# A change to a kernel

A Trainium2 kernel in raw Bass. Each change is traced through the code before it is run; then its result is given, and at the end why.

## The inputs

From the reference program:

~~~python
D_MODEL = 1024
BATCH = 1
SEQ = 256
DEPTH = 2
GRID_W = 64
CTX_LEN = 256
N_BRANCH = 4
BR_W = 512
A_HEADS = 4
A_DQK = 64
A_DV = 2 * A_DQK
A_QBLOCK = 128
ROPE_BASE = 10000.0
HY_W = BR_W
HY_ORDER = 2
HY_SHORT = 3
HY_BANDS = 16
HY_EMB = 1 + 2 * HY_BANDS
HY_HID = 64
HY_MIN_DECAY = math.log(1e-2) / 1.5
HY_MAX_DECAY = math.log(1e-2) / 0.3
FN_W = BR_W
FN_GROUPS = 4
DN_HEADS = 4
DN_DK = 128
DN_DV = 128
DN_SHORT = 3
DN_CHUNK = 64
D_FF = 4 * D_MODEL
EPS = 1e-6
OFF_AQ = 0
OFF_AK = OFF_AQ + A_HEADS * 2 * A_DQK
OFF_AV = OFF_AK + A_HEADS * 2 * A_DQK
OFF_HY = OFF_AV + A_HEADS * A_DV
OFF_FN = OFF_HY + (HY_ORDER + 1) * HY_W
OFF_DN = OFF_FN + FN_W
OFF_DZ = OFF_DN + DN_HEADS * (2 * DN_DK + DN_DV)
OFF_DA = OFF_DZ + DN_HEADS * DN_DV
OFF_DB = OFF_DA + 2 * DN_HEADS
N_IN = OFF_DB + 2 * DN_HEADS
kernel_name = 'hybrid_diffattn_hyena_fnet_gdn_dit'
F32 = jnp.float32
~~~

The reference program's inputs, by name, type and shape:

~~~text
x: float32 [1, 256, 1024]
c: float32 [1, 1024]
ctx: float32 [1, 256, 1024]
c_ctx: float32 [1024]
w_ada: float32 [2, 1024, 6144]
b_ada: float32 [2, 6144]
norm1: float32 [2, 1024]
norm2: float32 [2, 1024]
w_in: float32 [2, 1024, 5648]
attn_qk_gain: float32 [2, 2, 64]
attn_lambda: float32 [2, 4, 64]
attn_subln: float32 [2, 128]
hy_conv: float32 [2, 3, 1536]
hy_w1: float32 [2, 33, 64]
hy_b1: float32 [2, 64]
hy_freq: float32 [2, 2, 64]
hy_w2: float32 [2, 64, 64]
hy_b2: float32 [2, 64]
hy_w3: float32 [2, 64, 2048]
hy_bias: float32 [2, 2, 512]
dn_conv: float32 [2, 3, 1536]
dn_a_log: float32 [2, 2, 4]
dn_dt_bias: float32 [2, 2, 4]
dn_norm: float32 [2, 128]
w_gate: float32 [2, 4, 1024, 1024]
w_branch: float32 [2, 4, 512, 1024]
w_o: float32 [2, 1024, 1024]
w_mlp1: float32 [2, 1024, 4096]
w_mlp2: float32 [2, 4096, 1024]
~~~

## The kernel

This version passes the check below. Parts that the changes do not touch are left out, as marked.

~~~python
import math
from contextlib import ExitStack
import numpy as np
import concourse.bass as bass
from concourse import mybir
F32 = mybir.dt.float32
F32R = mybir.dt.float32r
ALU = mybir.AluOpType
ACT = mybir.ActivationFunctionType
AX = mybir.AxisListType.X
P = 128
D = 1024
# ... lines 13 to 16 left out
DEPTH = 2
# ... lines 18 to 29 left out
UNITS = 4
WORK = 4
# ... lines 32 to 34 left out
def constant_table():
# ... lines 36 to 49 left out
    put("ones", np.ones((P, P)))
# ... lines 51 to 62 left out
    put("one", np.ones((P, 1)))
# ... lines 64 to 96 left out
def build(nc, x, c, ctx, c_ctx, w_ada, b_ada, norm1, norm2, w_in, attn_qk_gain, attn_lambda, attn_subln,
# ... lines 98 to 100 left out
    with es:
# ... lines 102 to 105 left out
        tab = sb("tab", [P, table.shape[1]])
# ... lines 107 to 109 left out
        cols = sb("cols", [P, DEPTH, 2, P])
        mod = sb("mod", [P, DEPTH, MODS, 2])
        modrow = rows[:].rearrange("p a c -> p (a c)")
        rows_of = [rows, None]
        amp = sb("amp", [P, DEPTH, 2, KD, 2])
# ... lines 115 to 159 left out
        def const(name, rows_=P):
            a, n = TABLE[name]
            return tab[0:rows_, a:a + n]
        ident, ones = const("ident"), const("ones")
        gates_T = rstd[0:16, :]
        eps, one = const("eps"), const("one")
        psum = es.enter_context(nc.psum_tensor("psum", [P, 8, 512], F32))
        unit_bank = [psum[:, b, :] for b in range(UNITS)]
        work_bank = [psum[:, UNITS + b, :] for b in range(WORK)]
# ... lines 169 to 223 left out
        spectra = nc.dram_tensor("hy_spectra", (DEPTH, P, 2 * 5 * BR_W), F32).ap()
# ... lines 225 to 238 left out
        vm_banks = []
# ... lines 240 to 254 left out
        def reads_out(li, m):
            return li < DEPTH - 1 or m >= 2
# ... lines 257 to 259 left out
        def its_before(li, e):
            return 8 * li + (e if li < DEPTH - 1 else e - 4)
# ... lines 262 to 304 left out
        rows_loaded = [sem(f"rows_loaded{i}") for i in range(DEPTH)]
# ... lines 306 to 317 left out
        filled = sem("filled")
        work_free = [sem(f"work_free{b}") for b in range(WORK)]
        act_step, dve_step, pool_step = sem("act_step"), sem("dve_step"), sem("pool_step")
# ... lines 321 to 330 left out
        S = {n: sem(n) for n in names}
# ... lines 332 to 371 left out
        def toks(li):
            return slice(0, T) if li < DEPTH - 1 else slice(L, T)
        def tiles(li):
            return range(NT) if li < DEPTH - 1 else range(2, NT)
        def streams(li):
            return range(2) if li < DEPTH - 1 else range(1, 2)
# ... lines 378 to 413 left out
                first_unit[key, li] = at_unit
                at_unit += n
            at = tok_strip[key, li, j] = open_strip(key, by_rows(w_in[li], off)[j])
            if j == 3:
                for i in range(n):
                    tok_mark[key, li, i] = at_mark + i + 1
            at_mark += n if j == 3 else 1
            end_strip(at)
        def add_tokens(key, li, off):
            for j in range(4):
                add_token_strip(key, li, off, j)
        def add_dn_strip(li, t):
            nonlocal at_unit, at_mark
            s, kh = t // 2, t % 2
            if t == 0:
                first_strip["dn", li], first_unit["dn", li] = len(strips), at_unit
                at_unit += 12
            at = dn_strip[li, t] = open_strip("dn", by_columns(w_in[li], OFF_DN, 1536)[2 * DN_STRIPS[s] + kh])
            if kh:
                dn_mark[li, 2 * s], dn_mark[li, 2 * s + 1] = at_mark + 1, at_mark + 2
            at_mark += 1 + kh
            end_strip(at)
        FIRST_MODS = 2 * D // STRIP
        ATT_MODS = {3: 8, 7: 9, 11: 10, 15: 11}
        MERGE_CHUNK = 24
        def add_mods(li, groups, units=1):
            for g in groups:
                add(("mod", g), li, by_columns(w_ada[li], STRIP * g, STRIP), [1, units], units)
                if units == 0:
                    group_of[len(strips) - 1] = li, g
        add_mods(0, range(FIRST_MODS))
        for li in range(DEPTH):
            for t in range(12):
                add_dn_strip(li, t)
            add_tokens("dz", li, OFF_DZ)
            add_tokens("aq", li, OFF_AQ)
            add_tokens("ak", li, OFF_AK)
            add_tokens("av", li, OFF_AV)
            add_hy(li)
            add("fn", li, by_columns(w_in[li], OFF_FN, 512), [1, 2] * 2, 4)
            if li:
                at_unit, at_mark = at_unit + HEADS, at_mark + HEADS
            add("merge", li, [None] * 48, [1, 2, 1, 2, 2, 2] * 8, 64)
            add("wo", li, by_columns(w_o[li], 0, D), [1, 2] * 4, 8)
            for hf in range(2):
                add(("mlp1", hf), li, [None] * 16, [1, 2] * 8, 16)
                add(("mlp2", hf), li, [None] * 16, [2] * 16, 8)
        def wanted(n):
            k = split_no[n]
            return n if k is None or k < RING else opened_by_end[split_strips[k - RING]] + 0.5
        load_order = sorted(range(len(strips)), key=wanted)
        slot_no = [0] * len(strips)
        for at, n in enumerate(load_order):
            slot_no[n] = at
        def raw_of(n):
            return raw[:, slot_no[n] % RAW]
        def in_work_bank(li, g):
            return g >= FIRST_MODS
        def turned_in_unit(li, g):
            return FIRST_MODS * li + g + 1
        def turn_bank(li, g):
            return unit_bank[first_unit[("mod", g), li] % UNITS][:, STRIP:2 * STRIP]
        def mod_place(li, g):
            return g
        def strip_loop(key, li):
            s0, u0, m0 = first_strip[key, li], first_unit[key, li], first_mark[key, li]
            assert s0 % RAW == 0 and u0 % UNITS == 0 and split_no[s0] % RING == 0
            assert all(slot_no[n] == n for n in range(s0, s0 + 16))
            return s0, u0, m0
        block = es.enter_context(nc.Block())
        fill_at = {}
        @block.tensor
        def _(pe):
            n_fill = [0]
            n_unit = [0]
            n_strip = [0]
            def fill(key):
                n = n_fill[0]
                n_fill[0] += 1
                fill_at[key] = n
# ... lines 494 to 499 stand in the diff
                pe.wait_ge(S["lo_ready"], split_no[n] + 1)
                return whl[:, split_no[n] % RING]
            def plain_strip():
                n = n_strip[0]
                n_strip[0] += 1
                at = slot_no[n]
                pe.wait_ge(strip_loaded[at % RAW], 16 * (at // RAW + 1))
                return raw_of(n)
            def unit():
                n = n_unit[0]
                n_unit[0] += 1
                if n >= UNITS:
                    pe.wait_ge(unit_free[n % UNITS], n // UNITS)
                return unit_bank[n % UNITS]
            def mm(o_, a, b, start=True, stop=True):
                return nc.tensor.matmul(o_, a, b, start=start, stop=stop)
            def mm3(o_, a, b, first, last, shared=False):
                for i, (p_, q_) in enumerate(((0, 0), (1, 0), (0, 1))):
                    m = nc.tensor.matmul(o_, a(p_), b(q_), start=first and i == 0, stop=last and i == 2,
                                         skip_group_check=shared)
                return m
            def block_products(bank, w, cb, act, k0, kh, nk, tk):
                for k in range(KS):
                    m = mm3(bank[:, tk], lambda p_: w[:, p_, k, cb * P:(cb + 1) * P],
                            lambda q_: act(q_, k0 + k), kh + k == 0, kh == nk - 1 and k == KS - 1)
                return m
            def feature_strips(key, li, act, after=None, between=None, part_ready=None):
                assert first_strip[key, li] == n_strip[0] and first_unit[key, li] == n_unit[0]
                n_blocks = {"dn": 12, "wo": 8}[key]
                for s_ in range(n_blocks // 2):
                    banks = [unit(), unit()]
                    tk = toks(li) if key != "dn" else dn_toks(li, BLK[2 * s_])
                    for kh in range(2):
                        w = strip()
                        if part_ready and s_ == 0:
                            both_blocks(banks, w, act, kh, tk, part_ready)
                            if between:
                                between(2 * kh + 1)
                            continue
                        for cb in range(2):
                            m = block_products(banks[cb], w, cb, act(tk), KS * kh, kh, 2, tk)
                            if kh or cb:
                                m.then_inc(unit_done, 1)
                            if kh and after:
                                after(2 * s_ + cb)
                            if between:
                                between(4 * s_ + 2 * kh + cb)
            def both_blocks(banks, w, act, kh, tk, part_ready):
                for k in range(KS):
                    part_ready(KS * kh + k)
                    for cb in range(2):
                        m = mm3(banks[cb][:, tk], lambda p_: w[:, p_, k, cb * P:(cb + 1) * P],
                                lambda q_: act(tk)(q_, KS * kh + k), kh + k == 0, kh == 1 and k == KS - 1)
                        if k == KS - 1 and (kh or cb):
                            m.then_inc(unit_done, 1)
            def fn_piece(li, i):
                s_, kh, cb = i // 4, i // 2 % 2, i % 2
                if kh == 0 and cb == 0:
                    fn_banks[:] = [unit(), unit()]
                if cb == 0:
                    fn_w[0] = strip()
                m = block_products(fn_banks[cb], fn_w[0], cb, h_part(toks(li)), KS * kh, kh, 2, toks(li))
                if kh or cb:
                    m.then_inc(unit_done, 1)
            def h_part_ready(li, which):
                return lambda k: pe.wait_ge(S["h_ready"], KD * (2 * li + which) + k + 1)
            def h_part(tk):
                return lambda q_, k: hhl[:, q_, k, tk]
            token_banks = []
            def token_strip(key, li, j):
                tl = token_tiles(li, key)
                assert tok_strip[key, li, j] == n_strip[0]
                w = strip().rearrange("p q (k a) n -> p q k (a n)", k=2)
                if j == 0:
                    assert first_unit[key, li] == n_unit[0]
                    token_banks.clear()
                for i, m_ in enumerate(tl):
                    if j == 0:
                        token_banks.append(unit())
                    for k in range(2):
                        m = mm3(token_banks[i], lambda p_: hhl[:, p_, 2 * j + k, m_ * P:(m_ + 1) * P],
                                lambda q_: w[:, q_, k, :], j + k == 0, j == 3 and k == 1)
                    if j == 3 or m_ == NT - 1:
                        m.then_inc(unit_done, 1)
            def token_strips(key, li):
                for j in range(4):
                    token_strip(key, li, j)
            def mod_group(li, g):
                assert first_strip[("mod", g), li] == n_strip[0]
                bank = fill(("mg", li, g)) if in_work_bank(li, g) else unit()
                for kh in range(2):
                    w = plain_strip()
                    for k in range(KS):
                        m = mm(bank[32 * k:32 * k + 32, 0:STRIP], csil[:, KS * kh + k, :], w[:, k, :],
                               kh == 0, kh == 1)
                    m.then_inc(filled if kh and in_work_bank(li, g) else unit_done, 1)
                if 0 < mod_place(li, g) < FIRST_MODS:
                    mod_turn(li, g - 1)
            def mod_turn(li, g):
                pe.wait_ge(S["modrow_ready"], mod_place(li, g) + 1)
                b = fill(("mod", li, g)) if in_work_bank(li, g) else turn_bank(li, g)
                for i in range(2):
                    m = nc.tensor.transpose(b[:, i * P:(i + 1) * P], modrow[:, i * P:(i + 1) * P], ident)
                m.then_inc(filled if in_work_bank(li, g) else S["mod_turned"], 1)
            def turn(bank, src, ids=ident):
                for i, s in enumerate(src):
                    m = nc.tensor.transpose(bank[:, i * P:(i + 1) * P], s, ids)
                return m
            def filter_angles(i):
                if i == 0:
                    pe.wait_ge(hyf_loaded, FILTER_SMALL)
                    b = fill(("f1",))
                    mm(b[:, 0:L], f_w1[0:HY_EMB, :], f_feats[0:HY_EMB, :]).then_inc(filled, 1)
                else:
                    pe.wait_ge(S["hyf_sin"], 1)
                    b = fill(("f2",))
                    mm(b[:, 0:L], f_w2, f_s).then_inc(filled, 1)
            def filter_taps(li, n):
                half = slice(HY_HID * li, HY_HID * (li + 1))
                if li + n == 0:
                    pe.wait_ge(S["hyf_sin"], 2)
                    pe.wait_ge(hyt_loaded, FILTER_LARGE)
                for tt in range(2):
                    for dr in range(2):
                        b = fill(("f3", li, n, tt, dr))
                        mm(b, f_s[half, tt * P:(tt + 1) * P], f_w3[half, n, dr * 512:(dr + 1) * 512])\
                            .then_inc(filled, 1)
            def filter_scale(li, n):
                pe.wait_ge(S["hyf_taps"], 2 * li + n + 1)
                b = fill(("fs", li, n))
                for i in range(4):
                    m = mm(b, ones, f_z1[li][n][:, i, :], i == 0, i == 3)
                m.then_inc(filled, 1)
            def filter_spectrum(li, n):
                z = f_z0[li][n]
                for fc in range(4):
                    b = fill(("fk", li, n, fc))
                    for tt in range(2):
                        m = mm(b, f_dft[:, tt, fc * P:(fc + 1) * P], z[:, 2 * tt + fc // 2, :], tt == 0, tt == 1)
                    m.then_inc(filled, 1)
            def filter_nyquist(li, n):
                z = f_z0[li][n]
                b = fill(("fL", li, n))
                for tt in range(2):
                    m = mm(b, f_dft[:, tt, 2 * P:3 * P], z[:, 2 * tt, :], tt == 0, tt == 1)
                m.then_inc(filled, 1)
            def columns(li):
                pe.wait_ge(rows_loaded[li], ROWS_DONE[li])
                b = fill(("cols", li))
                nc.tensor.transpose(b[:, 0:100], rows_of[li][0:100, 0, :], ident[0:100, 0:100])
                n = 52 if li == 0 else 36
                nc.tensor.transpose(b[:, 128:128 + n], rows_of[li][0:n, 1, :], ident[0:n, 0:n]).then_inc(filled, 1)
# ... lines 652 to 658 stand in the diff
                    if g == 0:
                        filter_angles(1)
                    if g == 1:
                        pe.wait_ge(x_loaded, 32)
                        for k in range(KD):
                            b = fill(("x", k))
                            turn(b, [stage[:, m, k * P:(k + 1) * P] for m in range(NT)]).then_inc(filled, 1)
                        filter_taps(0, 0)
                    if g == 2:
                        filter_taps(0, 1)
                        columns(1)
                    if g == 4:
                        filter_scale(0, 0)
                    if g == 6:
                        filter_spectrum(0, 0)
                        filter_nyquist(0, 0)
                mod_turn(0, FIRST_MODS - 1)
                filter_scale(0, 1)
            def norm(li, which):
                tk = toks(li) if which else slice(0, T)
                n = 2 * li + which
                b = fill(("ms", li, which))
                pe.wait_ge(S["sq_summed"], n + 1)
                mm(b[:, tk], ones, tmp[:, 1, tk], True, False)
# ... lines 683 to 690 stand in the diff
                    b = fill(("gates", li))
                    for k in range(KD):
                        m = mm3(b[0:16, :], lambda p_: wab_hl[:, p_, k, :], lambda q_: hhl[:, q_, k, :],
                                k == 0, k == KD - 1)
                    m.then_inc(filled, 1)
                def gates_by_token():
                    pe.wait_ge(S["gates_turned"], li + 1)
                    b = fill(("dab", li))
                    for m_ in range(NT):
                        m = nc.tensor.transpose(b[:, 16 * m_:16 * m_ + 16], gates_T[:, m_ * P:(m_ + 1) * P],
                                                ident[0:16, 0:16])
                    m.then_inc(filled, 1)
                def sum_of_squares(p_):
                    pe.wait_ge(S["block_sq"], li * 4 + p_ - 3)
# ... lines 705 to 710 stand in the diff
                    for d in range(2):
                        mm(bt[:, :, 4 * d:4 * d + 4], const(f"tri{d}"), gv[:, :, 4 * d:4 * d + 4])
                    m = mm(b[:, 32:64], ones, small[:, 0:32])
                    m.then_inc(filled, 1)
                def by_token(blk):
                    pe.wait_ge(S["block_silu"], li * 12 + BLK.index(blk) + 1)
                    b = fill(("tok", li, blk))
                    turn(b, [qkvT[:, blk, m_ * P:(m_ + 1) * P] for m_ in range(NT)]).then_inc(filled, 1)
                def decay_row(e):
                    pe.wait_ge(S["g_split"], li + 1)
                    b = fill(("gcb", li, e))
                    m_, d = e // 2, e % 2
                    tri = tri_r[:, d, :]
                    for h in range(HEADS):
                        c0 = 8 * m_ + 4 * d + h
                        for p_ in range(2):
                            m = mm(b[:, h * P:(h + 1) * P], g_hl[:, p_, c0:c0 + 1].to_broadcast([P, P]), tri,
                                   p_ == 0, p_ == 1)
                    m.then_inc(filled, 1)
                def heads(b, a, r):
                    for h in range(HEADS):
                        m = mm(b[:, h * P:(h + 1) * P], a(h), r(h))
                    m.then_inc(filled, 1)
                def q_of(m_):
                    return lambda h: qkvT[:, h, m_ * P:(m_ + 1) * P]
                def k_of(m_):
                    return lambda h: qkvT[:, 4 + h, m_ * P:(m_ + 1) * P]
                def head_of(t):
                    return lambda h: t[:, h * P:(h + 1) * P]
                def key_products(m_):
                    pe.wait_ge(S["block_silu"], 12 * li + 4)
                    b = fill(("kk", li, m_))
                    heads(b, k_of(m_), k_of(m_))
                def query_products(m_):
                    pe.wait_ge(S["block_normed"], 4 * li + 4)
                    b = fill(("kq", li, m_))
                    heads(b, k_of(m_), q_of(m_))
                def decay_turned(e):
                    pe.wait_ge(S["decay_ready"], 8 * li + e + 1)
                    u = unit_of(e)
                    turn(fill(("dIT", li, e)), [head_of(dnI[:, u, :])(h) for h in range(HEADS)]).then_inc(filled, 1)
                def between(chunk):
                    if li == 0:
                        if chunk == 7:
                            gates()
                        if chunk == 4:
                            filter_nyquist(0, 1)
                        if chunk in (4, 12):
                            filter_taps(1, chunk // 12)
                        if chunk in (8, 16):
                            filter_scale(1, chunk // 16)
                        if chunk in (10, 18):
                            filter_spectrum(1, chunk // 18)
                            filter_nyquist(1, chunk // 18)
                        if chunk == 11:
                            gates_by_token()
                        if 16 <= chunk < 20:
                            by_token(chunk - 12)
                        if chunk >= 20:
                            sum_of_squares(chunk - 16)
                        if chunk == 20:
                            decay_sums()
                        return
                    if chunk == 3:
                        gates()
                    if chunk == 5:
                        gates_by_token()
                    if chunk in (9, 10):
                        by_token(chunk - 5)
                    if chunk == 10:
                        decay_sums()
                    if chunk in (11, 12):
                        by_token(chunk - 5)
                    if chunk == 13:
                        decay_row(0)
                        decay_row(1)
                    if chunk == 14:
                        key_products(0)
                    if chunk in (15, 16, 17):
                        decay_row(2 * chunk - 28)
# ... lines 791 to 856 left out
                def plain_products():
                    b = fill(("V64", li))
                    for st in range(4):
                        for h in range(HEADS):
                            i = HEADS * st + h
                            for d in range(2):
                                _, hi, lo = pairs(d)[d]
# ... lines 864 to 1070 left out
            def hyena(li):
                pieces = iter(range(8))
                def fn(n):
                    for _ in range(n):
# ... lines 1075 to 1117 left out
                                   fn_u_[:, g, s * L + tt * P:s * L + (tt + 1) * P], fch)
                        m.then_inc(unit_done if li else filled, 1)
            def fnet(li, gs):
                for s in streams(li):
                    for g in gs:
                        pe.wait_ge(S["fn_v"], fnn(li, s, g) + 1)
                        b = fill(("fy", li, s, g))
                        if li == 0:
                            for w in range(2):
                                for tt in range(2):
                                    m = mm(b[:, w * L:w * L + HALF], fn_vs[li][s][:, g, tt, w * P:(w + 1) * P],
                                           ftok[:, tt, w * L:w * L + HALF], tt == 0, tt == 1)
                            m.then_inc(filled, 1)
                            continue
                        for i_, (tt, w) in enumerate(((0, 0), (0, 1), (1, 0), (1, 1))):
                            m = mm(b[:, 0:L], fn_vs[li][s][:, g, tt, w * P:(w + 1) * P],
                                   ftok[:, tt, w * L:(w + 1) * L], i_ == 0, i_ == 3)
                        m.then_inc(filled, 1)
            def merge(li):
                tk = toks(li)
                s0, u0, m0 = strip_loop("merge", li)
                assert s0 == n_strip[0] and u0 == n_unit[0]
                n_strip[0] += 48
                n_unit[0] += 64
                def branch(n, mods=False):
                    for i in range(12):
                        jj, j = i // 6, i % 6
                        w = whl[:, i % RING]
                        if mods and i in (7, 11):
                            um_sum(n, i // 8)
                        if mods and i == 9:
                            um_turn(n, 0)
                        pe.wait_ge(S["lo_ready"], split_no[s0 + i] + 1 + n * 12)
                        if j < 4:
                            for cb in range(2):
                                g = j // 2 * 2 + cb
                                if j % 2 == 0:
                                    pe.wait_ge(unit_free[g], (u0 + 8 * jj) // UNITS + n * 4)
                                m = block_products(unit_bank[g], w, cb, h_part(tk), KS * (j % 2), j % 2, 2, tk)
                                if j % 2 or cb:
                                    m.then_inc(unit_done, 1)
                        else:
                            if i == 4:
                                pe.wait_ge(S["ysplit"], N_BRANCH * li + 1 + n)
                            for cb in range(2):
                                g = 2 * (j - 4) + cb
                                pe.wait_ge(unit_free[g], (u0 + 8 * jj) // UNITS + 1 + n * 4)
                                block_products(unit_bank[g], w, cb, lambda q_, k: y_hl[:, q_, k, tk], 0, 0, 1, tk)\
                                    .then_inc(unit_done, 1)
                    if mods:
                        um_turn(n, 1)
                if li == 0:
                    um_banks[:] = [work_bank[(n_fill[0] + a) % WORK] for a in (1, 2)]
                    with pe.Fori(0, N_BRANCH - 1) as n:
                        branch(n, mods=True)
                    branch(N_BRANCH - 1)
                else:
                    with pe.Fori(0, N_BRANCH) as n:
                        branch(n)
            def um_sum(n, jj):
                for r in range(2):
                    pe.wait_ge(um_step[r], 8 + 8 * (jj + 1) + n * 16)
                    for q in range(4):
                        m = mm(um_banks[0][32 * q:32 * q + 32, r * P:(r + 1) * P], ones[:, 0:32],
                               um_acc[:, r, q * P:(q + 1) * P])
                m.then_inc(S["vm_summed"], 1)
            def um_turn(n, jj):
                pe.wait_ge(S["vm_copied"], jj + 1 + n * 2)
                pe.wait_ge(S["vm_cols"], jj + 1 + n * 2)
                for r in range(2):
                    m = nc.tensor.transpose(um_banks[1][:, r * P:(r + 1) * P], um_row[:, r * P:(r + 1) * P], ident)
                m.then_inc(S["vm_turned"], 1)
            def tail(li):
                tk = toks(li)
                feature_strips("wo", li, lambda tk: lambda q_, k: acc_hl[:, q_, k, tk],
                               part_ready=lambda k: pe.wait_ge(S["acc_split"], KD * li + k + 1))
                norm(li, 1)
                for hf in range(2):
                    s0, u0, m0 = strip_loop(("mlp1", hf), li)
                    assert s0 == n_strip[0] and u0 == n_unit[0]
# ... lines 1198 to 1204 stand in the diff
                                pe.wait_ge(unit_free[2 * e + cb], u0 // UNITS + i)
                            for kh in range(2):
                                if li == 0 and e and kh:
                                    vm_sum(8 * hf, i)
                                pe.wait_ge(S["lo_ready"], split_no[s0 + 2 * e + kh] + 1 + i * 4)
                                if e == 0 and hf == 0:
                                    both_blocks(unit_bank, whl[:, kh], h_part, kh, tk, h_part_ready(li, 1))
                                    continue
                                for cb in range(2):
                                    m = block_products(unit_bank[2 * e + cb], whl[:, kh], cb, h_part(tk), KS * kh,
                                                       kh, 2, tk)
                                    if kh or cb:
                                        m.then_inc(unit_done, 1)
                        if li == 0:
                            vm_turn(8 * hf, i)
                    s0, u0, m0 = strip_loop(("mlp2", hf), li)
                    assert s0 == n_strip[0] and u0 == n_unit[0]
                    n_strip[0] += 16
                    n_unit[0] += 8
                    with pe.Fori(0, 2) as i:
                        for e in range(2):
                            for cb in range(2):
                                pe.wait_ge(unit_free[2 * e + cb], u0 // UNITS + i)
                            for kc in range(4):
                                if e == 0:
                                    for cb in range(2):
                                        pe.wait_ge(mlp_ready[cb], 1 + 8 * (2 * li + hf) + 2 * (kc + 1))
                                if li == 0 and kc == 3:
                                    vm_sum(8 * hf + 4 + e, i * 2)
                                pe.wait_ge(S["lo_ready"], split_no[s0 + 4 * e + kc] + 1 + i * 8)
                                for cb in range(2):
                                    block_products(unit_bank[2 * e + cb], whl[:, kc % RING], cb,
                                                   lambda q_, k: a_hl[:, q_, k, tk], KS * kc, kc, 4, tk)\
                                        .then_inc(unit_done, 1)
                            if li == 0:
                                vm_turn(8 * hf + 4 + e, i * 2)
            def vm_sum(n, i):
                pe.wait_ge(S["vm_step"], 8 + 8 * (UM + n + 1) + i * 8)
                for q in range(4):
                    m = mm(vm_banks[0][32 * q:32 * q + 32, 0:P], ones[:, 0:32], vm_acc[:, q * P:(q + 1) * P])
                m.then_inc(S["vm_summed"], 1)
            def vm_turn(n, i):
                pe.wait_ge(S["vm_copied"], UM + n + 1 + i)
                pe.wait_ge(S["vm_cols"], UM + n + 1 + i)
                nc.tensor.transpose(vm_banks[1][:, 0:P], vm_row, ident).then_inc(S["vm_turned"], 1)
            def leave():
                for i in range(4):
                    b = fill(("out", i))
                    m_, half = 2 + i % 2, i // 2
                    pe.wait_ge(S["x_added"], 24 * DEPTH - 4 + 4 * half)
                    turn(b, [xT[:, 4 * half + k, m_ * P:(m_ + 1) * P] for k in range(4)]).then_inc(filled, 1)
            start_()
            for li in range(DEPTH):
                norm(li, 0)
                if li == 0:
                    filter_spectrum(0, 1)
                dn(li)
                att(li)
                hyena(li)
                if li == 0:
                    fnet(li, range(HEADS))
                merge(li)
                tail(li)
            leave()
        def filled_bank(eng, key):
            n = fill_at[key]
            eng.wait_ge(filled, n + 1)
            return work_bank[n % WORK]
        def give_fill(eng, key):
            eng.sem_inc(work_free[fill_at[key] % WORK], 1)
        def unit_mark(key, li, i):
            if key == "dn":
                return dn_mark[li, i]
            if key in ("dz", "aq", "ak", "av"):
                return tok_mark[key, li, i]
            return first_mark[key, li] + 3 * (i // 2) + 2 + i % 2
        def unit_bank_of(eng, key, li, i):
            eng.wait_ge(unit_done, unit_mark(key, li, i))
            return unit_bank[(first_unit[key, li] + i) % UNITS]
        def split_hi(act, n, i=0, step=0, done=None):
# ... lines 1285 to 1308 left out
        def give_unit(eng, key, li, i):
            eng.sem_inc(unit_free[(first_unit[key, li] + i) % UNITS], 1)
# ... lines 1311 to 1371 left out
        def _(sp):
# ... lines 1373 to 1422 left out
            sp.dma_start(tab[:], table).then_inc(consts_loaded, 16)
# ... lines 1424 to 1432 left out
            for li in range(DEPTH):
# ... lines 1434 to 1493 left out
        def _(act):
# ... lines 1495 to 1507 left out
            def load_filter():
                for dst, src in [(f_feats[0:HY_EMB, :], feats_table[0:HY_EMB, :])] + \
                        [(small[:, HYC + i:HYC + i + 1], v.rearrange("a b -> (a b)").unsqueeze(1))
                         for i, v in enumerate((hy_b1, hy_b2))] + \
                        [(f_w1[0:HY_EMB, HY_HID * l:HY_HID * (l + 1)], hy_w1[l]) for l in range(DEPTH)] + \
                        [(small[HY_HID * l:HY_HID * (l + 1), HYC + 2 + i:HYC + 3 + i], hy_freq[l, i].unsqueeze(1))
                         for l in range(DEPTH) for i in range(2)]:
                    act.dma_start(dst, src).then_inc(hyf_loaded, 16)
                act.wait_ge(S["hyf_clear"], 1)
                for l in range(DEPTH):
# ... lines 1518 to 1553 left out
            def mod_row(li, g):
# ... lines 1555 to 1563 left out
                if in_work_bank(li, g):
                    step(copy(modrow, work_bank[fill_at["mg", li, g] % WORK][:, 0:STRIP]), S["modrow_ready"])
# ... lines 1566 to 1569 left out
            def norm(li, which):
# ... lines 1571 to 1594 left out
                if li and which == 0:
                    act.wait_ge(S["vm_turned"], UM + 16)
                    src = vm_banks[1][:, 0:P].rearrange("p (q m) -> p q m", q=4)[:, :, 0]
# ... lines 1598 to 1601 left out
            def dn(li):
# ... lines 1603 to 1618 left out
                def gates():
                    b = filled_bank(act, ("gates", li))
                    step(copy(gates_T, b[0:16, :]), S["gates_turned"])
                    give_fill(act, ("gates", li))
# ... lines 1623 to 1722 left out
                if li == 0:
# ... lines 1724 to 1730 left out
                    gates()
# ... lines 1732 to 1789 left out
                else:
                    ahead(0)
                    ahead(1)
                    gates()
# ... lines 1794 to 1912 left out
            def att(li):
# ... lines 1914 to 1944 left out
                def filters_loaded():
                    act.wait_ge(spectra_kept, 16 * DEPTH)
# ... lines 1947 to 2023 left out
            def hyena(li):
# ... lines 2025 to 2053 left out
                for s_ in ss:
                    for g in range(HEADS):
# ... lines 2056 to 2061 left out
                        if li:
                            act.sem_inc(unit_free[(first_unit["fn", li] + HEADS + g) % UNITS], 1)
# ... lines 2064 to 2076 left out
            def merge(li):
# ... lines 2078 to 2099 left out
                def branch(n, last=False):
# ... lines 2101 to 2106 left out
                    for i in range(12):
# ... lines 2108 to 2121 left out
                        if j in (1, 3):
                            for cb in range(2):
# ... lines 2124 to 2128 left out
                                act.sem_inc(unit_free[g], 1)
# ... lines 2130 to 2133 left out
            def vm_copy(n, i):
                act.wait_ge(S["vm_summed"], UM + n + 2 + i)
                copy(vm_row, vm_banks[0][:, 0:P]).then_inc(S["vm_copied"], 1)
            def vm_columns(ph, i):
                s_, c0 = vm_row_chunk(ph, 0)
                act.wait_ge(S["vm_turned"], UM + 4 * ph + 1 + i)
                src = vm_banks[1][:, 0:P].rearrange("p (q m) -> p q m", q=4)[:, :, 0]
                copy(mod[:, 1, bass.ds(i * 4 + 4 * c0, 4), s_], src).then_inc(S["vm_cols"], 1)
            def mlp(li):
                tk = toks(li)
                for hf in range(2):
                    s0, u0, m0 = strip_loop(("mlp1", hf), li)
                    r0 = 16 * (2 * li + hf)
                    with act.Fori(0, 4) as i:
                        for e in range(2):
# ... lines 2149 to 2152 left out
                            for cb in range(2):
# ... lines 2154 to 2157 left out
                                act.sem_inc(unit_free[g], 1)
# ... lines 2159 to 2161 left out
                    last = li == DEPTH - 1 and hf == 1
# ... lines 2163 to 2183 left out
            for li in range(DEPTH):
                norm(li, 0)
# ... lines 2186 to 2196 left out
                norm(li, 1)
                mlp(li)
            enter(act, ph(DEPTH, 0))
# ... lines 2200 to 2203 left out
        def _(dve):
# ... lines 2205 to 2260 left out
            def columns(li):
# ... lines 2262 to 2266 left out
            def start_():
                step(V.memset(f_w2, 0.0), S["hyf_clear"])
                step(V.memset(csil[:], 0.0))
                columns(0)
                for r in range(2):
                    dve.sem_inc(um_step[r], 8)
                dve.sem_inc(S["vm_summed"], 1)
                dve.sem_inc(S["vm_cols"], 1)
# ... lines 2275 to 2280 left out
                for g in range(FIRST_MODS):
# ... lines 2282 to 2285 left out
                    if g == 1:
                        filter_cut(0, 1)
                        columns(1)
# ... lines 2289 to 2299 left out
            def mod_cols(li, g):
# ... lines 2301 to 2311 left out
                else:
                    dve.sem_inc(unit_free[first_unit[("mod", g), li] % UNITS], 1)
# ... lines 2314 to 2331 left out
            def vm_sums(ph, i, step_, j):
                s_, _ = vm_row_chunk(ph, 0)
# ... lines 2334 to 2345 left out
            def norm(li, which):
# ... lines 2347 to 2396 left out
            def conv(key, li, blk, dst, base, tk, col=None, back=None):
# ... lines 2398 to 2416 left out
                dve.sem_inc(unit_free[at], 1)
            def t8(v):
                return v.rearrange("p (t e) -> p t e", t=NT)
            def dn(li):
# ... lines 2421 to 2592 left out
                if li == 0:
# ... lines 2594 to 2623 left out
                    dve.wait_ge(spectra_kept, 16 * DEPTH)
# ... lines 2625 to 2844 left out
            def merge(li):
# ... lines 2846 to 2854 left out
                def branch(n, last=False):
# ... lines 2856 to 2863 left out
                    for jj in range(2):
# ... lines 2865 to 2869 left out
                        for g in range(4):
# ... lines 2871 to 2883 left out
                            dve.sem_inc(unit_free[g], 1)
# ... lines 2885 to 2889 left out
            def residual(key, li, gate):
                n0, per = first_strip[key, li], (2 if key == "wo" else 4)
                for blk in range(KD):
# ... lines 2893 to 2908 left out
                    dve.sem_inc(unit_free[(first_unit[key, li] + blk) % UNITS], 1)
# ... lines 2910 to 2932 left out
            for li in range(DEPTH):
                norm(li, 0)
# ... lines 2935 to 2939 left out
                norm(li, 1)
                mlp(li)
            enter(dve, ph(DEPTH, 0))
# ... lines 2943 to 2946 left out
        def _(pool):
# ... lines 2948 to 2950 left out
            def norm(li, which):
# ... lines 2952 to 3005 left out
            def dn(li):
# ... lines 3007 to 3026 left out
                if li == 0:
# ... lines 3028 to 3033 left out
                    pool.wait_ge(spectra_kept, 16 * DEPTH)
# ... lines 3035 to 3092 left out
            for li in range(DEPTH):
                if li == 0:
                    norm(0, 0)
# ... lines 3096 to 3099 left out
                for _ in range(1 if li else 4):
                    lo_ahead(pool, rest.pop(0))
                pool.wait_ge(S["stat_ready"], 3 * li + (3 if li else 2))
                for m_ in tiles(li):
                    for _ in range((0, 0, 0, 1)[m_] if li else (0, 0, 1, 2)[m_]):
# ... lines 3105 to 3128 left out
                norm(li, 1)
                mlp(li)
                step(G.memset(small[:, 702:703], 0.0), pool_left)
                if li < DEPTH - 1:
                    norm(li + 1, 0)
# ... lines 3134 to 3158 left out
~~~

## The check

Each version is built for the chip and then run in the instruction-level simulator with its race detector on. The run must end, and the outputs must be finite and agree with the reference within bounds. A version can fail by a data race, a semaphore race, a deadlock, NaN or inf, wrong values, a read of memory that it has not written, or a refusal by the build. The simulator fills memory that was never written with NaN and refuses most reads of bytes that still belong to an earlier tile.

## Change 1, to the kernel above

~~~diff
--- before.py
+++ after.py
@@ -494,6 +494,13 @@
                 if n >= WORK:
                     pe.wait_ge(work_free[n % WORK], n // WORK)
                 return work_bank[n % WORK]
+            def cover(key, n, columns=512):
+                at = n_fill[0]
+                b = fill(("cover", key))
+                for _ in range(n):
+                    m = nc.tensor.matmul(b[:, 0:columns], ones, tab[:, 0:columns], start=True, stop=True)
+                m.then_inc(filled, 1)
+                pe.sem_inc(work_free[at % WORK], 1)
             def strip():
                 n = n_strip[0]
                 n_strip[0] += 1
@@ -652,7 +659,9 @@
             def start_():
                 pe.wait_ge(consts_loaded, 16)
                 columns(0)
+                cover("start", 11)
                 filter_angles(0)
+                cover("angles", 4)
                 pe.wait_ge(S["cT_ready"], 2)
                 for g in range(FIRST_MODS):
                     mod_group(0, g)
@@ -683,8 +692,11 @@
                 if n:
                     pe.wait_ge(S["last_sq"], 2 * n)
                     mm(b[:, tk], ones, rstd[:, tk], False, False)
+                if n == 2 * DEPTH - 1:
+                    cover(("sums", n), 3)
                 pe.wait_ge(S["last_sq"], 2 * n + 1)
                 mm(b[:, tk], ones, tmp[:, 0, tk], False, True).then_inc(filled, 1)
+                cover(("norm", n), (1, 8, 8, 4)[n])
             def dn(li):
                 def gates():
                     pe.wait_ge(S["wab_split"], li + 1)
@@ -705,6 +717,8 @@
                     b = fill(("ss", li, p_))
                     mm(b[:, dn_toks(li, BLK[p_])], ones, sq_slot(li, p_)).then_inc(filled, 1)
                 def decay_sums():
+                    if li:
+                        cover(("gates", li), 5)
                     pe.wait_ge(S["g_ready"], li + 1)
                     b = fill(("gcum", li))
                     bt = b[:, 0:32].rearrange("p (t e) -> p t e", t=NT)
@@ -1198,7 +1212,7 @@
                     n_strip[0] += 16
                     n_unit[0] += 16
                     if li == 0 and hf == 0:
-                        vm_banks[:] = [work_bank[(n_fill[0] + a) % WORK] for a in (1, 2)]
+                        vm_banks[:] = [work_bank[(n_fill[0] + a) % WORK] for a in (2, 3)]
                     with pe.Fori(0, 4) as i:
                         for e in range(2):
                             for cb in range(2):
~~~

### Trace

1. Hunks in order.
 - `cover(key, n, columns)`: takes a fill number, writes n matmuls `ones` x `tab[:, 0:512]` into that work bank, adds 1 to `filled` and, from PE, 1 to `work_free[at % WORK]`.
 - `start_`: `cover("start", 11)` after `columns(0)`, and `cover("angles", 4)` after `filter_angles(0)`.
 - `norm`: `cover(("sums", n), 3)` for n == 3, between two matmuls into `b`; `cover(("norm", n), ...)` after the last one, for every n.
 - `decay_sums`: a cover for li == 1 before the `gcum` fill.
 - `tail(0)`: the offsets of `vm_banks` go from (1, 2) to (2, 3).

2. The operands of `cover`. `b[:, 0:columns]` is 512 fp32, one 2 KiB bank, which the Trainium skill's PSUM page allows for one matmul. `ones` is 128 x 128 and `tab` is an SBUF table, both filled by the DMA on `consts_loaded`. PE runs `pe.wait_ge(consts_loaded, 16)` before the first cover. The width of `table` is in left-out lines, so whether 512 columns exist is not shown. Each matmul has start and stop set, so no group stays open in the cover's own bank.

3. `pe.sem_inc(work_free[...], 1)` is a sequencer operation and can fire before the cover's matmul has finished. Could another engine touch the bank too early? The only waiter on `work_free` in the printed code is `fill`, on PE, and what follows it is another TensorE write. The PSUM page states that matmuls start and complete in program order, so the early increment does no harm. For the count: bank 1 gets fill 1 (the start cover), which is freed to 1. Fill 5 waits for `5 // 4 = 1`, and the increment supplies it. In a later round the cover itself waits for n // 4, so all earlier frees have been seen before it adds its own. The count stays one per fill.

4. Start sequence. `columns(0)` is fill 0, the start cover 1, `f1` 2, the angles cover 3, and later fills are 4 and up. `filled` goes 1, 2, 3, 4 in the same order. A reader of `f1` waits for 3, which only `f1`'s matmul brings. These two covers keep the numbering, since each is opened and closed between complete fills.

5. The `vm_banks` offsets. Call the fill count at `merge(0)` M. `um_banks` are M+1 and M+2. `norm(0, 1)` takes `ms` = M and its cover = M+1, so the count at the MLP is M+2 and the new `vm_banks` are M+4 and M+5, that is banks M and M+1 mod 4.
 - The cover writes M+1, which was `um_banks[0]`. The last ACT copy out of it is ordered by `pe.wait_ge(S["vm_copied"], jj + 1 + n * 2)` in the last `um_turn`. That closes it.
 - `vm_banks[0]` is the bank of `ms` (0, 1). Is its reader finished before `vm_sum` writes? `vm_sum` stands at e == 1, kh == 1. PE has by then passed `both_blocks(..., h_part_ready(li, 1))`, which waits for `h_ready`, and h is the normalised result that comes from reading this bank. So the read is before the write.
 - `vm_banks[1]` is the cover's bank, used only by PE until then.

6. On to layer 1: `norm(1, 0)` takes `ms` = M+2 and its cover = M+3, neither of them a `vm_bank`. `um_banks[1]` = M+2 was last read for `vm_cols`, and the later waits `pe.wait_ge(S["vm_cols"], UM + n + 1 + i)` count past it. `gates(1)` is M+4, equal to `vm_banks[0]`; its last ACT copy is ordered by the `vm_copied` wait of the last `vm_turn`. `dab` is M+5, equal to `vm_banks[1]`, which ACT reads in `norm(1, 0)`. PE's wait for `gates_turned`, which ACT gives later in its own program, orders that read. The shift from (1, 2) to (2, 3) thus matches the extra cover.

7. `decay_sums` for li == 1: the cover opens and closes before `b = fill(("gcum", li))`. No fill stands open, because `by_token(5)` has already given its increment. The numbering holds.

8. `norm` with n = 3, the only trip that takes the `sums` cover. Let k be the fill number of `("ms", 1, 1)`. Before it, `filled` will reach k from fills 0 to k-1. The PE order is:
 - `b = fill(("ms", li, which))`, number k;
 - `mm(b[:, tk], ones, tmp[:, 1, tk], True, False)`, no increment;
 - wait for `last_sq` >= 6, then `mm(b[:, tk], ones, rstd[:, tk], False, False)`, no increment;
 - the cover: fill k+1, three matmuls into another bank, `m.then_inc(filled, 1)`, so `filled` = k+1;
 - wait for `last_sq` >= 7, then `mm(b[:, tk], ones, tmp[:, 0, tk], False, True).then_inc(filled, 1)`, so `filled` = k+2.

9. Does the reader of `ms` need the second of these increments? `filled_bank` says `n = fill_at[key]` and `eng.wait_ge(filled, n + 1)`. For this key that is `filled >= k+1`, which the cover's increment already meets. The last matmul into bank k % 4 can still be waiting for `last_sq` 7 when the reader goes on. The reader's own lines in `norm` are left out, but `filled` is the only semaphore that the closing matmul raises, and nothing in the diff changes the reader to k+2. A reader wait on `last_sq` would not help either, since PE issues the closing matmul after that value.

10. Could `work_free` or bank choice rescue this? The cover has its own bank (k+1) % 4, so the accumulation bits in bank k are safe and the sum itself is computed rightly. Only the order is lost: the reader's access to bank k % 4 and PE's third write have nothing between them. The PSUM page also says that two engines on one bank and quadrant at once raise a collision, and that a reader can get wrong data. With a late `last_sq`, the sum would also lack one term. Deadlock does not follow from this: `filled` still reaches k+2 and every later fill has its exact count.

11. The other `norm` trips: the `("norm", n)` cover follows the closing matmul, so `filled` is k+1 from `ms` and k+2 from the cover, in order. For n = 3 the norm cover is k+2 and gives k+3. Later readers in `leave` wait for the right totals.

12. Weighing. The bank shift, the early `work_free` increment and the other covers close on printed lines. The `sums` cover swaps the order of two `filled` increments against their fill numbers, on every schedule. Both increments come from PE in a fixed order, so the fault appears as an unordered PSUM read against the closing matmul of `("ms", 1, 1)`, ahead of any judged output value. Wrong values are the second possibility. The forecast is a data race in the last norm of layer 1.

Verdict before the run: it fails with a data race (chance of passing: 5 in 100).

### Result

The version failed with a data race.

~~~text
PsumBankConflict: PSUM bank conflict (core 0): Activation READ(psum) and the earlier PE WRITE(psum) both use PSUM bank 5, partitions 0-31, and nothing orders them: the earlier instruction is PE instruction #8251 and engine Activation is only synchronized with PE instructions through #8250.
Prior Instruction I-7248 :  PE Matmult wait:S[last_sq]>=7 out=[dt.float32@psum_set+2816:[[4096, 128], [1, 256]]] in=[dt.float32@tmp_set+256:[[1024, 128], [1, 256]], dt.float32@tab_set+128:[[900, 128], [1, 128]]] start_tensor_calc=False stop_tensor_calc=True tile_size=(128, 128) tile_position=(0, 0)  update:S[filled]++1
Current Instruction I-12213 : ACT Activation wait:S[filled]>=410 out=[dt.float32@rstd_set+256:[[512, 128], [1, 256]]] in=[dt.float32@psum_set+2816:[[4096, 128], [1, 256]], dt.float32@tab_set+898:[[900, 128], [1, 1]], 0.0009765625, 0] func=ActivationFunctionType.Ln  update:S[act_step]++1
~~~

## Trying a fix

Steps 8 and 9 found it. PE's closing matmul waits `last_sq` >= 7; Activation's Ln waits `filled` >= 410, so `ms` is fill 409, work bank 1, PSUM bank 5. The `sums` cover supplies 410. A repair must number that cover before `ms`, yet can leave its matmuls in place.

~~~diff
--- before.py
+++ after.py
@@ -496,6 +496,8 @@
                 return work_bank[n % WORK]
             def cover(key, n, columns=512):
-                at = n_fill[0]
-                b = fill(("cover", key))
+                if ("cover", key) not in fill_at:
+                    fill(("cover", key))
+                at = fill_at["cover", key]
+                b = work_bank[at % WORK]
                 for _ in range(n):
                     m = nc.tensor.matmul(b[:, 0:columns], ones, tab[:, 0:columns], start=True, stop=True)
@@ -687,4 +689,6 @@
                 tk = toks(li) if which else slice(0, T)
                 n = 2 * li + which
+                if n == 2 * DEPTH - 1:
+                    fill(("cover", ("sums", n)))
                 b = fill(("ms", li, which))
                 pe.wait_ge(S["sq_summed"], n + 1)
~~~

The `sums` cover becomes fill 409 and `ms` fill 410. The cover then raises `filled` to 410 and the closing matmul to 411, which is what `filled_bank` asks for. Later fill numbers and each bank's count of releases stay as they were. The risk is a left-out reader that fixes the bank of `ms`, or a fault later in the last layer that this race hid. Both look small. Chance of passing: 91 in 100.

The patched version passed the check.

The run confirms that `ms` numbered after the `sums` cover closes the race and that no hidden fault follows in the simulator; the patched version was not run on a chip. The patch cures the fault and leaves the three matmuls where the change put them. It gives up a little freedom: PE now waits for both work banks before the first `ms` matmul. A reader's wait one higher would also serve, so numbering the cover before `ms` is not the only repair, though the try says that a repair must do it.

## Why change 1 failed

The rule is in the code: `filled` counts completed fills, and a reader waits for its own number by `eng.wait_ge(filled, n + 1)`, so increments have to come in the order of the numbers. Before the change, `norm` took no other number between `fill(("ms", li, which))` and its closing matmul.

A chip is exposed too. Nothing holds ACT until the last term is added, and the Trainium skill's PSUM page says two engines on one bank and quadrant at once raise a collision, with wrong data mostly returned to a colliding reader (not run).

The trace in hindsight. Steps 8 and 9 decided it, and they hold. Step 9 left the reader's lines in `norm` open; the message settles them as an Activation `Ln` waiting on `filled`. Step 2's doubt about the width of `tab` is settled by the row of 900 elements in the message, which is more than 512. The bank shift of steps 5 and 6 recounts correctly: M+4 and M+5 fall on banks M and M+1 mod 4, and the patched version keeps that shift. Step 12's wrong values were named as a second possibility of the same lost order, which the patch restores.

To carry over. When filler work that takes a number on a shared completion counter is inserted, check whether an earlier number is still open at that point. If it is, the filler's increment meets the wait meant for the earlier item.
